# A change to a kernel

A Trainium2 kernel in Tile for eight cores. Each change is traced through the code before it is run; then its result is given, and at the end why.

## The inputs

From the reference program:

~~~python
D_MODEL = 2048
BATCH = 1
SEQ = 512
DEPTH = 1
GRID_W = 64
CTX_LEN = 256
EPS = 1e-6
N_MOD = 6
M_HEADS = 4
M_HEAD_DIM = 256
M_WIDTH = M_HEADS * M_HEAD_DIM
M_CHUNK = 64
M_GATES = 4 * M_HEADS
M_COLS = 4 * M_WIDTH + M_GATES
CV_WIDTH = D_MODEL - M_WIDTH
CV_KSIZE = 31
CV_COLS = 2 * CV_WIDTH
D_MIX = M_WIDTH + CV_WIDTH
N_COLS = M_COLS + CV_COLS
PEER_HEADS = 8
PEER_NKEYS = 128
PEER_EXPERTS = PEER_NKEYS * PEER_NKEYS
PEER_QDIM = 256
PEER_HALF = PEER_QDIM // 2
PEER_TOPK = 16
PEER_BLOCK = 128
kernel_name = 'hybrid_mlstm_conformer_peer_dit'
_drawn_inputs = setup_float32
def setup_float32(seed: int = 0) -> dict:
    key = jax.random.key(0)
    ks = jax.random.split(key, 24)
    D = D_MODEL
    def nrm(k, shape, s):
        return jax.random.normal(k, shape, jnp.float32) * s
    gate_base = jnp.concatenate([jnp.zeros((M_HEADS,), jnp.float32), jnp.linspace(3.0, 6.0, M_HEADS, dtype=jnp.float32),
                                 jnp.zeros((M_HEADS,), jnp.float32), jnp.linspace(3.0, 6.0, M_HEADS, dtype=jnp.float32)])
    return {
        'x': nrm(ks[0], (BATCH, SEQ, D), 1.0),
        'c': nrm(ks[1], (BATCH, D), 1.0),
        'ctx': nrm(ks[2], (BATCH, CTX_LEN, D), 1.0),
        'c_ctx': nrm(ks[3], (D,), 1.0),
        'w_mod': nrm(ks[4], (DEPTH, D, N_MOD * D), 0.5 * D ** -0.5),
        'b_mod': nrm(ks[5], (DEPTH, N_MOD * D), 0.02),
        'g_mix': 1.0 + nrm(ks[6], (DEPTH, D), 0.02),
        'g_ffn': 1.0 + nrm(ks[7], (DEPTH, D), 0.02),
        'w_in': nrm(ks[8], (DEPTH, D, N_COLS), D ** -0.5),
        'b_gate': gate_base + nrm(ks[9], (DEPTH, M_GATES), 0.1),
        'g_mhn': 1.0 + nrm(ks[10], (DEPTH, M_WIDTH), 0.02),
        'conv_w': nrm(ks[11], (DEPTH, CV_KSIZE, CV_WIDTH), CV_KSIZE ** -0.5),
        'conv_b': nrm(ks[12], (DEPTH, CV_WIDTH), 0.02),
        'cn_g': 1.0 + nrm(ks[13], (DEPTH, CV_WIDTH), 0.02),
        'cn_b': nrm(ks[14], (DEPTH, CV_WIDTH), 0.02),
        'w_out': nrm(ks[15], (DEPTH, D_MIX, D), D_MIX ** -0.5),
        'w_query': nrm(ks[16], (DEPTH, D, PEER_HEADS * PEER_QDIM), D ** -0.5),
        'sub_keys': nrm(ks[17], (DEPTH, 2, PEER_NKEYS, PEER_HALF), PEER_HALF ** -0.5),
        'u_emb': nrm(ks[18], (DEPTH, PEER_EXPERTS, D), D ** -0.5),
        'v_emb': nrm(ks[19], (DEPTH, PEER_EXPERTS, D), 1.0),
        'g_final': 1.0 + nrm(ks[20], (D,), 0.02),
    }
def setup_float32(seed=0):
    import zlib
    import numpy as np
    out = dict(_drawn_inputs(seed))
    spreads = {}
    factors = {'g_mix': 3.34,
     'g_mhn': 67.899,
     'conv_b': 4.159,
     'cn_g': 56.284,
     'cn_b': 60.404,
     'g_final': 23.435,
     'g_ffn': 11.752}
    for name, (base, spread) in spreads.items():
        noise = np.random.default_rng([zlib.crc32(name.encode()), seed]).standard_normal(out[name].shape)
        drawn = base * np.exp(spread * noise) if base else spread * noise
        out[name] = __import__('jax').numpy.asarray(drawn.astype(out[name].dtype))
    for name, factor in factors.items():
        out[name] = (out[name] * factor).astype(out[name].dtype)
    return out
def setup_inputs():
    return {k: jnp.asarray(v).astype(jnp.bfloat16) for k, v in setup_float32(0).items()}
~~~

## The kernel

This version passes the check below. Parts that the changes do not touch are left out, as marked.

~~~python
import ml_dtypes
import numpy as np
import concourse.bass as bass
import concourse.tile as tile
from concourse import mybir
from concourse.kernels.custom_comms.mesh import (
    tile_mesh_allgather_device,
    tile_mesh_alltoall_device,
    tile_mesh_einops_device,
)
BF = mybir.dt.bfloat16
F32 = mybir.dt.float32
U32 = mybir.dt.uint32
ACT = mybir.ActivationFunctionType
OP = mybir.AluOpType
GROUPS = [list(range(8))]
EPS = 1e-6
# ... lines 18 to 29 left out
def tables():
# ... lines 31 to 34 left out
    mask = np.zeros((2, 128, 2, 4, 256), np.float32)
    for half in range(2):
        t = half * 256 + np.arange(256)
        for j in range(4):
            ss = s[j][:, None]
# ... lines 40 to 42 left out
def kernel(tc: tile.TileContext, ins: dict, outs: list) -> None:
    nc = tc.nc
    pid = nc.partition_id()
    head = pid // 2
    half = pid % 2
# ... lines 48 to 55 left out
    def ag(o, i, pat, stream=None, **sizes):
        tile_mesh_allgather_device(tc, o, i, pat, sizes=sizes or None, replica_groups=GROUPS, stream=stream)
# ... lines 58 to 60 left out
    with ExitStack() as es:
        cp = es.enter_context(tc.sbuf_pool(name="cp", bufs=1))
        pp = es.enter_context(tc.psum_pool(name="pp", bufs=1))
# ... lines 64 to 68 left out
        def alloc(n, top=False):
# ... lines 70 to 73 left out
            off = h[1] - n if top else h[0]
# ... lines 75 to 89 left out
        def T(shape, dt, name, bufs=1, top=False, off=None):
            n = int(np.prod(shape[1:])) * size_of[dt]
            n = (n + 31) // 32 * 32
            if name not in placed:
                placed[name] = (alloc(n * bufs, top) if off is None else off, n * bufs, off is None)
            return cp.tile(shape, dt, name=name, tag=name, bufs=bufs, offset=placed[name][0])
        def free(*names):
            for x in names:
                off, n, own = placed.pop(x)
                if own:
                    give(off, n)
# ... lines 101 to 107 left out
        def mm(shape=(128, 512), name="mm"):
            return pp.tile(list(shape), F32, name=name, tag="mm", bufs=3)
        def sm(shape=(128, 512), name="sm"):
            return pp.tile(list(shape), F32, name=name, tag="sm", bufs=3)
        def tpb(shape, name="tp"):
            return pp.tile(list(shape), BF, name=name, tag="tp", bufs=2)
        C_GFFN, C_GMHN, C_CB, C_CG, C_CBB, C_BM, C_CW = 0, 2, 4, 5, 6, 7, 15
# ... lines 115 to 119 left out
        def ld256(name, src):
            w = T([128, 16, 256], BF, name)
            return w, nc.sync.dma_start(out=w[:], in_=src)
        def ld128(name, c0):
            w = T([128, 16, 128], BF, name)
            return w, nc.sync.dma_start(out=w[:], in_=w_in[:, :, bass.ds(c0, 128)])
# ... lines 126 to 135 left out
        w_sc1, _ = ld256("wm1", mod_cols(1))
        mhalf = T([128, 8], F32, "mhalf")
# ... lines 138 to 143 left out
        cols = T([128, 46], F32, "cols")
        scol = T([128, 16, 2], F32, "scol")
        SH = T([128, 16, 4], BF, "SH")
        ss = T([128, 6, 2], F32, "ss")
        rt = T([128, 6], F32, "rt")
        xh = T([128, 16, 768], BF, "xh")
        xl = T([128, 16, 768], BF, "xl")
        for nm, n in (("wk", 4096), ("wvg", 4224), ("wq", 8192), ("wca", 4096), ("wcb", 4096), ("wo", 8192)):
            placed[nm] = (alloc(n), n, True)
        xt = T([128, 6, 2048], BF, "xt", top=True)
        def ldx(h):
            hc = slice(h * 1024, h * 1024 + 1024)
            r = [nc.sync.dma_start(out=xt[:, 0:2, hc], in_=ins["ctx"][0][:, hc].rearrange("(a p) c -> p a c", p=128))]
            for a in range(2):
                r.append(nc.sync.dma_start(out=xt[:, 2 + 2 * a : 4 + 2 * a, hc], in_=ins["x"][0][a * 256 : a * 256 + 256, hc].rearrange("(a p) c -> p a c", p=128)))
# ... lines 159 to 162 left out
        nc.gpsimd.memset(mhalf[:], -0.5)
# ... lines 164 to 168 left out
        nc.scalar.activation(sg[:], colsC[:, 0:32], ACT.Sigmoid)
# ... lines 170 to 174 left out
        def mod_own(w, bias, name):
            ps = sm((128, 2, 4), "mod_ps")
            for a in range(2):
                for k in range(16):
                    nc.tensor.matmul(ps[:, a, :], w[:, k, a * 128 : a * 128 + 128], sil[:, :, k], start=(k == 0), stop=(k == 15))
            t = T([128, 2, 2], F32, "modt", bufs=2)
            o = T([128, 2, 2], F32, name)
            nc.vector.tensor_copy(t[:], ps[:, :, 2:4])
            nc.vector.tensor_add(o[:], ps[:, :, 0:2], t[:])
            last[0] = nc.vector.tensor_tensor(o[:], o[:], bias.unsqueeze(2).to_broadcast([128, 2, 2]), op=OP.add)
            return o
        last = [None]
        cps_d = tpb([128, 20], "colsD_ps")
# ... lines 188 to 193 stand in the diff
        def stat(tt, h, eng):
            hc = slice(h * 1024, h * 1024 + 1024)
            if eng == "a":
                junk = T([128, 1024], BF, "junk", top=True)
                nc.scalar.activation(junk[:], xt[:, tt, hc], ACT.Square, accum_out=ss[:, tt, h : h + 1])
            else:
                junkv = T([128, 1024], BF, "junkv", top=True)
                return nc.vector.scalar_tensor_tensor(
                    junkv[:], xt[:, tt, hc], 1.0, xt[:, tt, hc], op0=OP.mult, op1=OP.mult, accum_out=ss[:, tt, h : h + 1]
                )
        for tt in range(6):
            lv = stat(tt, 0, "avaava"[tt]) or (tt and lv)
# ... lines 206 to 208 left out
        gmixb = colsD[:, 0:16].rearrange("p (r a) -> p r a", a=2).unsqueeze(3).to_broadcast([128, 8, 2, 2])
        sc4 = scol[:].rearrange("p (r a) v -> p r a v", a=2)
        nc.vector.tensor_scalar(sc4, scall[:], 1.0, None, op0=OP.add)
        have_sc = nc.vector.tensor_mul(sc4, sc4, gmixb)
        upad = T([128, 8, 94], BF, "upad")
        after(nc.gpsimd.memset(upad[:], 0.0), have_sc)
        after(ldrow(rowsB, 0, 2, ins["g_ffn"][0][bass.ds(pid * 256, 256)], nc.gpsimd), have_sc)
        after(ldrow(rowsB, 2, 2, ins["g_mhn"][0][bass.ds(head * 256, 256)], nc.gpsimd), have_sc)
        after(ldrow(rowsB, 4, 1, ins["conv_b"][0][bass.ds(pid * 128, 128)], nc.gpsimd), have_sc)
        after(ldrow(rowsB, 5, 1, ins["cn_g"][0][bass.ds(pid * 128, 128)], nc.gpsimd), have_sc)
        after(ldrow(rowsB, 6, 1, ins["cn_b"][0][bass.ds(pid * 128, 128)], nc.gpsimd), have_sc)
        for j in range(2, 6):
            after(ldrow(rowsB, 3 + 2 * j, 2, ins["b_mod"][0][bass.ds(pid * 256 + j * 2048, 256)], nc.gpsimd), have_sc)
        after(nc.gpsimd.dma_start(out=rowsB[15:46, :], in_=ins["conv_w"][0][:, bass.ds(pid * 128, 128)]), have_sc)
# ... lines 223 to 225 left out
        GROW = (0, 64, 32, 96)
        for j in range(4):
            after(nc.gpsimd.dma_start(out=bgb[GROW[j] : GROW[j] + 1, :], in_=ins["b_gate"][0:1, bass.ds(head + 4 * j, 1)]), have_sc)
        wgz = T([128, 16, 128], BF, "wgz")
        after(nc.gpsimd.memset(wgz[:], 0.0), have_sc)
        selm = T([64, 2, 128], F32, "selm")
# ... lines 232 to 238 stand in the diff
        nc.sync.dma_start(out=wg[:], in_=w_in[:, :, 4096:4112])
        wvg = T([128, 16, 132], BF, "wvg")
        nc.sync.dma_start(out=wvg[:, :, 0:128], in_=w_in[:, :, bass.ds(pid * 128 + 2048, 128)])
        wq, _ = ld256("wq", w_in[:, :, bass.ds(head * 256, 256)])
        wcb, _ = ld128("wcb", pid * 128 + 5136)
        wca, _ = ld128("wca", pid * 128 + 4112)
        kps = [mm(), mm()]
        xps = {}
        def xpose(k):
            ps = xps[k] = pp.tile([128, 768], BF, name="xps", tag=("tp", "sm")[k % 2], bufs=(2, 3)[k % 2])
            for tt in range(6):
                nc.tensor.transpose(ps[:, tt * 128 : tt * 128 + 128], xt[:, tt, k * 128 : k * 128 + 128], ident[:])
        def xevac(k):
            ps = xps[k]
            for v, sl in ((0, slice(256, 768)), (1, slice(0, 256))):
                nc.scalar.activation(xh[:, k, sl], ps[:, sl], ACT.Copy, scale=scol[:, k, v : v + 1])
            for v, sl in ((0, slice(256, 768)), (1, slice(0, 256))):
                nc.vector.scalar_tensor_tensor(xl[:, k, sl], ps[:, sl], scol[:, k, v : v + 1], xh[:, k, sl], op0=OP.mult, op1=OP.subtract)
        for k in range(4):
            xpose(k)
        for k in range(16):
            xevac(k)
            if k < 12:
                xpose(k + 4)
            for i, xx in enumerate((xh, xl)):
# ... lines 264 to 285 stand in the diff
        def bcast_rows(dst_ps, col):
            nc.tensor.matmul(dst_ps, col.to_broadcast([128, 128]), identf[:], start=True, stop=True)
        for b in range(2):
            rps = sm((128, 3, 128), "rps")
            for j in range(3):
                bcast_rows(rps[:, j, :], rt[:, b * 3 + j : b * 3 + j + 1])
            nc.scalar.copy(Rbc[:, b * 384 : b * 384 + 384], rps[:].rearrange("p a b -> p (a b)"))
# ... lines 293 to 295 left out
        nc.vector.tensor_copy(Ro[:], Rbc[:, bass.ds(256 + half * 256, 256)])
        nc.vector.tensor_scalar(Rq[:], Ro[:], 1.0 / 16, None, op0=OP.mult)
        free("xt", "junk", "junkv", "wm1", "sg", "silf", "scall")
        KT = T([128, 2, 2, 768], BF, "KT")
        QT = T([128, 2, 2, 256], BF, "QT")
        V = T([128, 6, 257], BF, "V")
        after(nc.gpsimd.memset(V[:, :, 256:257], 1.0), have_sc)
        so = T([128, 2, 256], F32, "so")
        acol = T([128, 6, 2], F32, "acol")
        emx = T([128, 2, 2], F32, "emx")
        Mb = T([128, 2, 256], F32, "Mb")
        diag = T([128, 31, 128], BF, "diag")
        mask = T([128, 2, 4, 256], BF, "mask")
        def bias_cols(w, ct, name):
            ps = sm((128, 4), "bps")
            for k in range(16):
                nc.tensor.matmul(ps[:], w[:, k, ct * 128 : ct * 128 + 128], SH[:, k, :], start=(k == 0), stop=(k == 15))
            b = T([128, 2], F32, name)
            tmp = T([128, 2], F32, "btmp", bufs=2)
            nc.vector.tensor_copy(tmp[:], ps[:, 2:4])
            nc.vector.tensor_add(b[:], ps[:, 0:2], tmp[:])
            return b
        def evac_hl(ps, n, R, bias, hi_dst, lo_dst):
            t = T([128, 512], F32, "evt", bufs=3)
            nc.vector.tensor_tensor(t[:, 0:n], ps, R, op=OP.mult)
            nc.scalar.activation(hi_dst, t[:, 0:n], ACT.Identity, bias=bias)
            nc.vector.scalar_tensor_tensor(lo_dst, t[:, 0:n], bias, hi_dst, op0=OP.add, op1=OP.subtract)
        wo, d = ld256("wo", w_in[:, :, bass.ds(head * 256 + 3072, 256)])
        after(d, have_sh)
        w_late = {}
        for j in (2, 4):
            w_late[j], _ = ld256(f"wm{j}", mod_cols(j))
        KTo = T([128, 2, 768], BF, "KTo")
        Vo = T([128, 6, 128], BF, "Vo")
        kb = bias_cols(wk, 0, "kb")
        for v in range(2):
            s0, n = (256, 512) if v == 0 else (0, 256)
            evac_hl(kps[v][:, 0:n], n, Rbc[:, s0 : s0 + n], kb[:, v : v + 1], KTo[:, 0, s0 : s0 + n], KTo[:, 1, s0 : s0 + n])
        kd = dp.tile([8, 128, 2, 768], BF, name="kd", tag="kd")
        ag(kd[:], KTo[:], "R p a t -> S R p a t", "k")
        cps_b = tpb([128, 46], "cols_ps")
        nc.tensor.transpose(cps_b[:], rowsB[:], ident[:46, :46])
        nc.vector.tensor_copy(cols[:], cps_b[:])
        for j in range(31):
            nc.gpsimd.tensor_scalar(diag[:, j, :], ident[:], cols[:, C_CW + j : C_CW + j + 1], None, op0=OP.mult)
        gt = T([128, 6, 128], F32, "gt")
        nc.gpsimd.memset(gt[:], 0.0)
        irow = T([64, 768], F32, "irow")
        frow = T([64, 768], F32, "frow")
        lf = T([64, 768], F32, "lf")
        Bc = T([64, 768], F32, "Bc")
        nc.gpsimd.memset(Bc[:], 0.0)
        Mo = T([64, 256], F32, "Mo")
        exo = T([64, 256], F32, "exo")
        vps = []
        for b in range(2):
            ps = mm((128, 3, 132), "vps")
            vps.append(ps)
            for j in range(3):
                tt = b * 3 + j
                tk = slice(tt * 128, tt * 128 + 128)
                for k in range(16):
                    nc.tensor.matmul(ps[:, j, :], xh[:, k, tk], wvg[:, k, :], start=(k == 0), stop=False)
                for k in range(16):
                    nc.tensor.matmul(ps[:, j, 128:132], xl[:, k, tk], wvg[:, k, 128:132], start=False, stop=(k == 15))
            for j in range(3):
                tt = b * 3 + j
                g4 = gt[:, tt, :].rearrange("p (f d z) -> p d f z", f=2, d=2)[:, :, :, 0]
                nc.vector.tensor_scalar(g4, ps[:, j, 128:132].rearrange("p (d f) -> p d f", d=2), rt[:, tt : tt + 1], None, op0=OP.mult)
        vbc = bias_cols(wvg, 0, "vbc")
        gbc = bias_cols(wgz, 0, "gbc")
        nc.vector.tensor_copy(bgc[:], bgb[:])
        nc.vector.tensor_scalar(gbc[:], gbc[:], bgc[:], None, op0=OP.add)
        vb_ps = sm((128, 2, 128), "vb_ps")
        for v in range(2):
            bcast_rows(vb_ps[:, v, :], vbc[:, v : v + 1])
        vb = T([128, 2, 128], F32, "vb")
        nc.scalar.copy(vb[:], vb_ps[:])
        grs = []
        for b in range(2):
            gr = sm((128, 3, 128), "grow")
# ... lines 377 to 393 stand in the diff
        for r in range(2):
            dkt = nc.sync.dma_start(out=KT[:, :, r, :], in_=kd[bass.ds(head * 2 + r, 1), :, :, :].rearrange("o p a t -> (o p) a t"))
        vd = dp.tile([8, 128, 6, 128], BF, name="vd", tag="vd")
        ag(vd[:], Vo[:], "R p a e -> S R p a e", "k2")
        for r in range(2):
            dv = nc.sync.dma_start(out=V[:, :, r * 128 : r * 128 + 128], in_=vd[bass.ds(head * 2 + r, 1), :, :, :].rearrange("o p a e -> (o p) a e"))
        nc.vector.scalar_tensor_tensor(lf[:], frow[:], 0.0, lf[:], op0=OP.min, op1=OP.subtract)
        def scan(dst, src, o0, o1):
            nc.vector.tensor_tensor_scan(dst[0:1, :], src[0:1, :], src[0:1, :], 0.0, op0=o0, op1=o1)
            a, b = slice(0, 256), slice(256, 768)
            nc.vector.tensor_tensor_scan(
                dst[32:33, a][:, ::-1], src[32:33, a][:, ::-1], src[32:33, a][:, ::-1], 0.0, op0=o0, op1=o1
            )
            nc.vector.tensor_tensor_scan(
# ... lines 408 to 428 stand in the diff
            ps = mm()
            for k in range(16):
                nc.tensor.matmul(ps[:], w[:, k, :], xh[:, k, 256:768], start=(k == 0), stop=(k == 15))
            t = T([128, 512], F32, "evt", bufs=3)
            nc.vector.tensor_tensor(t[:], ps[:], Rbc[:, 256:768], op=OP.mult)
            if nm == "cb1":
                nc.scalar.activation(t[:], t[:], ACT.Sigmoid, bias=cb[:, 0:1])
            tabs.append((t, cb))
        nc.vector.scalar_tensor_tensor(
            upad[:, :, 15:79], tabs[1][0][:].rearrange("p (a b) -> p a b", a=8), tabs[1][1][:, 0:1],
            tabs[0][0][:].rearrange("p (a b) -> p a b", a=8), op0=OP.add, op1=OP.mult,
        )
        acol_ps = sm((128, 6, 2), "acol_ps")
        for tt in range(6):
            nc.tensor.matmul(acol_ps[:, tt, :], irow[:, tt * 128 : tt * 128 + 128], selm[:, :, 0], start=True, stop=True)
        nc.vector.tensor_copy(acol[:], acol_ps[:])
        ecol_ps = sm((128, 2, 2), "ecol_ps")
        for t2 in range(2):
            nc.tensor.matmul(ecol_ps[:, t2, :], exo[:, t2 * 128 : t2 * 128 + 128], selm[:, :, 0], start=True, stop=True)
        Mb_ps = sm((128, 2, 256), "Mb_ps")
        for d in range(2):
            nc.tensor.matmul(Mb_ps[:, d, :], selm[:, d, :], Mo[:], start=True, stop=True)
        nc.vector.tensor_copy(Mb[:], Mb_ps[:])
        cps = mm(name="cps")
# ... lines 453 to 462 stand in the diff
        uT_off = alloc(64 * 1024)
        un_off = alloc(12 * 1024)
        w_late[5], _ = ld256("wm5", mod_cols(5))
        xo = T([128, 4, 256], BF, "xo")
        nc.sync.dma_start(out=xo[:], in_=ins["x"][0][:, bass.ds(pid * 256, 256)].rearrange("(a p) c -> p a c", p=128))
# ... lines 468 to 483 stand in the diff
                    for k in range(8):
                        nc.tensor.transpose(ps[:, k, :], un[:, (kk * 8 + k) * 128 : (kk * 8 + k + 1) * 128], ident[:])
                    if kk == 0:
                        nc.vector.tensor_copy(uT[:, 0:8, :], ps[:])
# ... lines 488 to 493 stand in the diff
            for k in range(16):
                nc.tensor.matmul(ps[:, 0:256], wo[:, k, ct * 128 : ct * 128 + 128], xh[:, k, own], start=(k == 0), stop=(k == 15))
            t = T([128, 512], F32, "evt", bufs=3)
# ... lines 497 to 505 stand in the diff
                    nc.scalar.activation(W[:, d, st, :], Mb[:, d, :], ACT.Exp, scale=-1.0, bias=acol[:, st, d : d + 1])
                else:
                    nc.vector.scalar_tensor_tensor(
                        W[:, d, st, :], Mb[:, d, :], acol[:, st, d : d + 1], mask[:, d, st - 2, :], op0=OP.subtract, op1=OP.max
                    )
                    nc.scalar.activation(W[:, d, st, :], W[:, d, st, :], ACT.Exp, scale=-1.0)
        y = T([128, 2, 512], F32, "y")
        cbias = cols[:, C_CB : C_CB + 1]
        nc.scalar.activation(y[:, 0, :], cps[:], ACT.Identity, bias=cbias)
        nc.scalar.activation(y[:, 1, :], cps[:], ACT.Square, bias=cbias)
        for st in range(6):
            ps = mm()
            i = 0
            for a, b in ((0, 0), (1, 0), (0, 1)):
                for dt in range(2):
                    nc.tensor.matmul(ps[:, 0:256], KT[:, a, dt, st * 128 : st * 128 + 128], QT[:, b, dt, :], start=(i == 0), stop=(i == 5))
                    i += 1
            nc.scalar.copy(Ssb[:, st, :], ps[:, 0:256])
        cst_ps = sm((128, 2, 4), "cst_ps")
# ... lines 525 to 529 left out
        csta = T([128, 8, 8], F32, "csta")
        ag(csta[:], csto[:], "R p f -> S p R f", "c")
        nps = {}
        def numer(d):
            for t2 in range(2):
                ps = nps[d, t2] = mm((128, 257), "nps")
                for st in range(6):
                    nc.tensor.matmul(ps[:], Pb[:, d, st, t2 * 128 : t2 * 128 + 128], V[:, st, :], start=(st == 0), stop=(st == 5))
                nc.scalar.copy(num[d][:, t2, :], ps[:])
        for d in range(2):
            for st in range(6):
# ... lines 541 to 550 stand in the diff
        nc.vector.tensor_tensor(dinv[:], dinv[:], emx[:].rearrange("p t d -> p d t"), op=OP.max)
        nc.vector.reciprocal(dinv[:], dinv[:])
        hss = T([128, 2], F32, "hss")
        hfs = []
        for t2 in range(2):
            hf = T([128, 256], F32, "hf", bufs=2)
            nc.vector.tensor_scalar(hf[:], num[0][:, t2, 0:256], dinv[:, 0, t2 : t2 + 1], None, op0=OP.mult)
            nc.vector.scalar_tensor_tensor(hf[:], num[1][:, t2, 0:256], dinv[:, 1, t2 : t2 + 1], hf[:], op0=OP.mult, op1=OP.add)
            hj = T([128, 256], BF, "hj", bufs=2)
            nc.scalar.activation(hj[:], hf[:], ACT.Square, accum_out=hss[:, t2 : t2 + 1])
# ... lines 561 to 575 stand in the diff
            hn = T([128, 256], BF, "hn", bufs=2)
            nc.vector.tensor_scalar(hn[:], hfs[t2][:], hss[:, t2 : t2 + 1], None, op0=OP.mult)
            for et in range(2):
                nc.tensor.transpose(hT_ps[:, et, t2 * 128 : t2 * 128 + 128], hn[:, et * 128 : et * 128 + 128], ident[:])
        for et in range(2):
# ... lines 581 to 603 stand in the diff
        xd = T([128, 2, 512], BF, "xd")
        for ct in range(2):
            ps = tpb([128, 512], "xo_ps")
            for tt in range(4):
                nc.tensor.transpose(ps[:, tt * 128 : tt * 128 + 128], xo[:, tt, ct * 128 : ct * 128 + 128], ident[:])
            nc.vector.tensor_copy(xd[:, ct, :], ps[:])
        skT = T([128, 2, 128], BF, "skT")
        sk_ps = tpb([128, 2, 128], "sk_ps")
        for q in range(2):
            nc.tensor.transpose(sk_ps[:, q, :], skn[:, q, :], ident[:])
# ... lines 614 to 620 stand in the diff
            ps = mm()
            for kt in range(16):
                if kt < 8:
                    h, et = kt // 2, kt % 2
                    rhs = mall[:, 2 * h : 2 * h + 2, et, :]
                else:
                    rhs = cvall[:, kt - 8, :]
                nc.tensor.matmul(ps[:], wout[:, kt, ct * 128 : ct * 128 + 128], rhs, start=(kt == 0), stop=(kt == 15))
            nc.vector.scalar_tensor_tensor(x1T[:, ct, :], ps[:], m_ga1[:, ct, 0:1], xd[:, ct, :], op0=OP.mult, op1=OP.add)
            sq = T([128, 512], BF, "sq", bufs=2)
            nc.scalar.activation(sq[:], x1T[:, ct, :], ACT.Square)
            if ct == 1:
                fill(1)
            for tt in range(4):
                nc.tensor.matmul(sq2_ps[:, ct, tt : tt + 1], sq[:, tt * 128 : tt * 128 + 128], ones_b[:], start=True, stop=True)
        sqo = T([128, 8], F32, "sqo")
        nc.vector.tensor_copy(sqo[:], sq2_ps[:].rearrange("p a b -> p (a b)"))
        sqa = T([128, 16, 4], F32, "sqa")
        ag(sqa[:].rearrange("p (r c) t -> p r (c t)", r=8), sqo[:], "R p f -> S p R f", "h")
        fill(2)
        r2 = T([128, 4], F32, "r2")
        nc.vector.tensor_reduce(r2[:], sqa[:].rearrange("p r t -> p t r"), axis=mybir.AxisListType.X, op=OP.add)
        nc.vector.tensor_scalar(r2[:], r2[:], 1.0 / 2048, EPS, op0=OP.mult, op1=OP.add)
        nc.gpsimd.tensor_tensor(r2[:], r2[:], mhalf[:, 0:4], op=OP.pow)
        r2_ps = sm((128, 4, 128), "r2_ps")
        for tt in range(4):
            bcast_rows(r2_ps[:, tt, :], r2[:, tt : tt + 1])
        free("y", "csto", "csta", "cst", "crs", "cvT", "xo")
        h2 = T([128, 2, 8, 512], BF, "h2")
        for ct in range(2):
            t = T([128, 512], F32, "h2t", bufs=2)
            h2o = T([128, 512], BF, "h2o", bufs=2)
            nc.vector.tensor_tensor(t[:], x1T[:, ct, :], r2_ps[:].rearrange("p a b -> p (a b)"), op=OP.mult)
            nc.scalar.activation(h2o[:], t[:], ACT.Identity, scale=gs2[:, ct : ct + 1], bias=m_sh2[:, ct, 0:1])
            ag(h2[:, ct, :, :], h2o[:], "R p t -> S p R t", f"h{ct}")
        fill(5)
        free("xd", "wout", "mall", "cvall")
        gact = T([128, 16, 512], BF, "gact")
        G = [T([128, 8, 16, 16], BF, f"G{tt}") for tt in range(4)]
        def h2k(j):
            return h2[:, j // 8, j % 8, :]
# ... lines 662 to 672 stand in the diff
        gao = T([16, 256], F32, "gao")
        def x1_exchange():
            for tt in range(4):
                ps = sm((128, 256), "x1ps")
                for ct in range(2):
                    nc.tensor.transpose(ps[:, ct * 128 : ct * 128 + 128], x1T[:, ct, tt * 128 : tt * 128 + 128], identf[:])
                nc.scalar.copy(x1t[:, tt, :], ps[:])
            a2a(x1o[:], x1t[:], "R (S t) a f -> S (R t) a f", "c")
            ga_ps = sm((16, 2, 128), "ga_ps")
            for a in range(2):
                nc.tensor.matmul(ga_ps[:, a, :], m_ga2[:, a, 0:1].to_broadcast([128, 16]), identf[:], start=True, stop=True)
            nc.scalar.copy(gao[:], ga_ps[:].rearrange("p a b -> p (a b)"))
            ag(ga2[:], gao[:], "R t f -> S (R t) f", "c")
        free("wq2", "h2t", "h2o", "sq")
# ... lines 687 to 691 left out
        gsrc = ins["g_final"][:].rearrange("(g f) -> g f", g=8)
        for g in range(8):
            nc.sync.dma_start(out=gfb[g * 16 : g * 16 + 16, :], in_=gsrc[g : g + 1, :].to_broadcast([16, 256]))
        give(un_off, 12 * 1024)
# ... lines 696 to 699 left out
        def scores(tt):
            ps = sm((128, 2, 128), "s_ps")
            for q in range(2):
                nc.tensor.matmul(ps[:, q, :], qT[:, q, tt * 128 : tt * 128 + 128], skT[:, q, :], start=True, stop=True)
            nc.scalar.copy(s4[:, tt, :, :], ps[:])
        def topk(tt):
# ... lines 706 to 713 left out
            nc.vector.tensor_scalar(nm[:], top[:, :, 0], -1.0, None, op0=OP.mult)
            E = T([128, 128], BF, "E", bufs=2)
            nc.scalar.activation(E[:], s[:, 1, :], ACT.Exp, bias=nm[:, 1:2])
            w1 = T([128, 16], F32, "w1", bufs=2)
            nc.scalar.activation(w1[:], top[:, 0, :], ACT.Exp, bias=nm[:, 0:1])
            cand = T([128, 16, 16], F32, "cand", bufs=2)
            t2b = top[:, 1, :].unsqueeze(1).to_broadcast([128, 16, 16])
            nc.vector.tensor_tensor(cand[:], top[:, 0, :].unsqueeze(2).to_broadcast([128, 16, 16]), t2b, op=OP.add)
# ... lines 722 to 744 left out
            nc.vector.tensor_scalar(w1b[:], w1[:], Z[:], None, op0=OP.mult)
            Ew = T([128, 16, 128], BF, "Ew", bufs=2)
            nc.gpsimd.tensor_tensor(
                Ew[:], E[:].unsqueeze(1).to_broadcast([128, 16, 128]), w1b[:].unsqueeze(2).to_broadcast([128, 16, 128]), op=OP.mult
            )
            Q = T([128, 16, 128], BF, "Q", bufs=2)
            nc.vector.tensor_tensor(
                Q[:], s[:, 1, :].unsqueeze(1).to_broadcast([128, 16, 128]), thr[:].unsqueeze(2).to_broadcast([128, 16, 128]), op=OP.is_ge
            )
            nc.vector.tensor_tensor(Q[:], Q[:], Ew[:], op=OP.mult)
            Qr = T([128, 16, 128], BF, "Qr", bufs=2)
            a2a(Qr[:], Q[:], "R (S t) a j -> S (R a) t j", "q")
            st_[tt] = [ixf, Qr]
        def index_exchange(tt):
            scT_ps = sm((16, 128), "scT_ps")
            nc.tensor.transpose(scT_ps[:], st_[tt][0][:], identf[:])
            scT = T([16, 128], BF, "scT", bufs=2)
            nc.scalar.copy(scT[:], scT_ps[:])
            sr = T([128, 16], BF, "sr", bufs=2)
            a2a(sr[:], scT[:].rearrange("p (s t) -> p s t", s=8), "R a S t -> S (R a) t", "q")
            st_[tt].append(sr)
        def onehot(tt):
            P1 = T([128, 16, 128], BF, "P1", bufs=2)
            nc.vector.tensor_tensor(
                P1[:], iota[:].unsqueeze(1).to_broadcast([128, 16, 128]), st_[tt][2][:].unsqueeze(2).to_broadcast([128, 16, 128]), op=OP.is_equal
            )
            st_[tt].append(P1)
        def gates_out(tt):
            _, Qr, _, P1 = st_[tt]
            Gs = T([128, 8, 16, 16], BF, "Gs")
            for g in range(4):
                ps = sm((128, 4, 128), "g_ps")
# ... lines 777 to 782 left out
                else:
                    nc.scalar.copy(dst, src)
            a2a(G[tt][:].rearrange("p r i t -> p r (i t)"), Gs[:].rearrange("p s i t -> p s (i t)"), "R p S f -> S p R f", "g")
        v_e = ins["v_emb"][0].rearrange("(i p) d -> p i d", p=128)
        vts = {}
        def ffn1(i):
            fill(i + 1 - len(uts))
            ps = mm()
# ... lines 791 to 800 stand in the diff
        plan = {
            0: [x1_exchange], 2: [lambda: index_exchange(0)], 3: [lambda: topk(1)], 4: [lambda: onehot(0)],
            5: [lambda: index_exchange(1)], 6: [lambda: gates_out(0), lambda: topk(2), lambda: onehot(1)],
            8: [lambda: index_exchange(2)], 9: [lambda: gates_out(1), lambda: topk(3), lambda: onehot(2)],
# ... lines 805 to 810 left out
        free("qT", "s4", "sw", "cand", "cw", "Q", "Ew", "h2", "x1T", "x1t")
        fin = {}
        def finish(tt):
# ... lines 814 to 819 left out
            nc.vector.scalar_tensor_tensor(fj[:], yf[:], 1.0, yf[:], op0=OP.mult, op1=OP.mult, accum_out=fss[:])
            fps = sm((128, 1), "fps")
            nc.tensor.matmul(fps[:], blk[:], fss[:], start=True, stop=True)
            fr = T([128, 1], F32, "fr", bufs=2)
            nc.vector.tensor_scalar(fr[:], fps[:], 1.0 / 2048, EPS, op0=OP.mult, op1=OP.add)
            nc.gpsimd.tensor_tensor(fr[:], fr[:], mhalf[:, 0:1], op=OP.pow)
            ob = T([128, 256], BF, "obf", bufs=2)
            nc.vector.scalar_tensor_tensor(ob[:], yf[:], fr[:], gfb[:], op0=OP.mult, op1=OP.mult)
            oa = T([128, 2048], BF, "oa", bufs=2)
            ag(oa[:].rearrange("p (g f) -> p g f", g=8), ob[:], "R (g t) f -> S (R t) g f", "o", t=16)
            nc.sync.dma_start(out=out[tt * 128 : tt * 128 + 128, :], in_=oa[:])
        acts = {}
        def make_act(tt, groups):
            if tt not in acts:
                acts[tt] = T([128, 16, 128], BF, "act", bufs=2)
            for g in groups:
                gi = slice(4 * g, 4 * g + 4)
                nc.vector.tensor_tensor(
                    acts[tt][:, gi, :].rearrange("p i (r t) -> p i r t", r=8),
                    gact[:, gi, tt * 128 : tt * 128 + 128].rearrange("p i (r t) -> p i r t", r=8),
                    G[tt][:, :, gi, :].rearrange("p r i t -> p i r t"), op=OP.mult,
# ... lines 841 to 843 left out
        for tt in range(4):
            rs = T([128, 256], BF, "rs", bufs=2)
            for c in range(4):
                po = T([128, 2, 256], BF, "po", bufs=4)
                ps = mm()
# ... lines 849 to 862 left out
~~~

## The check

Each version is built for the chip and then run in the instruction-level simulator with its race detector on. The run must end, and the outputs must be finite and agree with the reference within bounds. A version can fail by a data race, a semaphore race, a deadlock, NaN or inf, wrong values, a read of memory that it has not written, or a refusal by the build. The simulator fills memory that was never written with NaN and refuses most reads of bytes that still belong to an earlier tile. Tile gives a tile its slot at its first write; tiles of one tag take their slots in the order in which the code first writes them, while other ready work may be reordered; a deadlock over slots is found when the kernel is built. The race detector takes semaphore waits and drains, with what follows from them, as order. Queue order serves between TensorE's matmuls and transposes, except in the row-tile case below; on another engine it does not order a compute instruction's write after an earlier compute instruction's read, whatever the distance. It also counts as data races, when nothing orders them, two engines on one PSUM bank and 32-partition quadrant, reads included; two matmuls from different row tiles of one tiling mode into one bank and quadrant; and two Pool instructions in which different Q7 cores both read or both write the same 16 partitions, the cores being counted from each operand's start partition. A wait on an engine's compute instruction covers its earlier compute instructions. Most reads of SBUF or PSUM bytes last written under another tensor's name are refused, padding included.

## Change 1, to the kernel above

~~~diff
--- before.py
+++ after.py
@@ -188,6 +188,7 @@
         nc.tensor.transpose(cps_d[:], rowsD[:], ident[:20, :20])
         nc.vector.tensor_copy(colsD[:], cps_d[:])
         m_sc1 = mod_own(w_sc1, colsD[:, 18:20], "m_sc1")
+        wk, d = ld128("wk", pid * 128 + 1024)
         xh1 = ldx(1)
         scall = T([128, 8, 2, 2], F32, "scall")
         ag(scall[:], m_sc1[:], "R p c v -> S p R c v", "a")
@@ -232,7 +233,6 @@
         after(nc.gpsimd.memset(selm[:], 0.0), have_sc)
         for d in range(2):
             after(nc.gpsimd.memset(selm[32 * d : 32 * d + 1, d, :], 1.0), have_sc)
-        wk, d = ld128("wk", pid * 128 + 1024)
         placed["wm0"] = (alloc(8192, True), 8192, True)
         w_sh1, _ = ld256("wm0", mod_cols(0))
         wg = T([128, 16, 16], BF, "wg")
@@ -264,22 +264,19 @@
                 for v in range(2):
                     s0, n = (256, 512) if v == 0 else (0, 256)
                     nc.tensor.matmul(kps[v][:, 0:n], wk[:, k, :], xx[:, k, s0 : s0 + n], start=(k == 0 and i == 0), stop=(k == 15 and i == 1))
+            if 4 <= k < 10:
+                stat(k - 4, 1, "av"[k % 2])
             if k == 3:
                 m_sh1 = mod_own(w_sh1, colsD[:, 16:18], "m_sh1")
                 shall = T([128, 8, 2, 2], F32, "shall")
                 ag(shall[:], m_sh1[:], "R p c v -> S p R c v", "a")
-        if True:
-            for tt in range(6):
-                stat(tt, 1, "av"[tt % 2])
-            if True:
-                nc.vector.tensor_add(rt[:], ss[:, :, 0], ss[:, :, 1])
-                nc.vector.tensor_scalar(rt[:], rt[:], 1.0 / 2048, EPS, op0=OP.mult, op1=OP.add)
-                nc.gpsimd.tensor_tensor(rt[:], rt[:], mhalf[:, 0:6], op=OP.pow)
-            if True:
-                wg4 = wg[:].rearrange("p k (j h) -> p k j h", h=4)[:, :, :, bass.ds(head, 1)]
-                nc.vector.tensor_copy(wvg[:, :, 128:132].unsqueeze(3), wg4)
-                for j in range(4):
-                    nc.gpsimd.tensor_copy(wgz[:, :, GROW[j] : GROW[j] + 1], wvg[:, :, 128 + j : 129 + j])
+        nc.vector.tensor_add(rt[:], ss[:, :, 0], ss[:, :, 1])
+        nc.vector.tensor_scalar(rt[:], rt[:], 1.0 / 2048, EPS, op0=OP.mult, op1=OP.add)
+        nc.gpsimd.tensor_tensor(rt[:], rt[:], mhalf[:, 0:6], op=OP.pow)
+        wg4 = wg[:].rearrange("p k (j h) -> p k j h", h=4)[:, :, :, bass.ds(head, 1)]
+        nc.vector.tensor_copy(wvg[:, :, 128:132].unsqueeze(3), wg4)
+        for j in range(4):
+            nc.gpsimd.tensor_copy(wgz[:, :, GROW[j] : GROW[j] + 1], wvg[:, :, 128 + j : 129 + j])
         Rbc = T([128, 768], F32, "Rbc")
         Ro = T([128, 256], F32, "Ro")
         Rq = T([128, 256], F32, "Rq")
@@ -377,17 +374,33 @@
             for j in range(3):
                 nc.tensor.transpose(gr[:, j, :], gt[:, b * 3 + j, :], identf[:])
             grs.append(gr[:].rearrange("p a b -> p (a b)"))
+        own = bass.ds(256 + half * 256, 256)
+        qst = []
+        def qproj(ct):
+            qb = bias_cols(wq, ct, f"qb{ct}")
+            nc.vector.tensor_scalar(qb[:], qb[:], 1.0 / 16, None, op0=OP.mult)
+            ps = mm()
+            for i in range(32):
+                k, xx = i // 2, (xh, xl)[i % 2]
+                nc.tensor.matmul(ps[:, 0:256], wq[:, k, ct * 128 : ct * 128 + 128], xx[:, k, own], start=(i == 0), stop=(i == 31))
+            qst.append((ps, qb))
+        def qevac(ct):
+            ps, qb = qst[ct]
+            evac_hl(ps[:, 0:256], 256, Rq[:], qb[:, 0:1], QT[:, 0, ct, :], QT[:, 1, ct, :])
         segs = ((0, 0, 256, 1), (0, 256, 384, 0), (1, 0, 384, 0))
         for b, c0, c1, v in segs:
             nc.scalar.activation(frow[:, b * 384 + c0 : b * 384 + c1], grs[b][64:128, c0:c1], ACT.Identity, bias=gbc[64:128, v : v + 1])
         nc.scalar.activation(lf[:], frow[:], ACT.Abs)
         nc.scalar.activation(lf[:], lf[:], ACT.Exp, scale=-1.0)
-        nc.scalar.activation(lf[:], lf[:], ACT.Ln, bias=1.0)
         for b, c0, c1, v in segs:
             nc.vector.tensor_scalar(irow[:, b * 384 + c0 : b * 384 + c1], grs[b][0:64, c0:c1], gbc[0:64, v : v + 1], None, op0=OP.add)
+        qproj(0)
         for tt in range(6):
             v = 1 if tt < 2 else 0
             vin = nc.vector.scalar_tensor_tensor(Vo[:, tt, :], vps[tt // 3][:, tt % 3, 0:128], rt[:, tt : tt + 1], vb[:, v, :], op0=OP.mult, op1=OP.add)
+        qevac(0)
+        nc.scalar.activation(lf[:], lf[:], ACT.Ln, bias=1.0)
+        qproj(1)
         w_late[3], d = ld256("wm3", mod_cols(3))
         after(d, vin)
         nc.sync.dma_start(out=mask[:], in_=t_mask[bass.ds(half, 1), :, :].rearrange("o p (d j t) -> (o p) d j t", d=2, j=4))
@@ -408,21 +421,11 @@
                 dst[32:33, b][:, ::-1], src[32:33, b][:, ::-1], src[32:33, b][:, ::-1], dst[32:33, 0:1], op0=o0, op1=o1
             )
         scan(Bc, lf, OP.add, OP.bypass)
-        own = bass.ds(256 + half * 256, 256)
-        qev = []
-        for ct in range(2):
-            qb = bias_cols(wq, ct, f"qb{ct}")
-            nc.vector.tensor_scalar(qb[:], qb[:], 1.0 / 16, None, op0=OP.mult)
-            ps = mm()
-            for i in range(32):
-                k, xx = i // 2, (xh, xl)[i % 2]
-                nc.tensor.matmul(ps[:, 0:256], wq[:, k, ct * 128 : ct * 128 + 128], xx[:, k, own], start=(i == 0), stop=(i == 31))
-            if ct == 0:
-                nc.vector.tensor_sub(irow[:], irow[:], Bc[:])
-                scan(frow, irow, OP.max, OP.max)
-                nc.vector.tensor_copy(Mo[:], frow[:, bass.ds(256 + half * 256, 256)])
-                nc.vector.tensor_add(exo[:], Mo[:], Bc[:, bass.ds(256 + half * 256, 256)])
-            evac_hl(ps[:, 0:256], 256, Rq[:], qb[:, 0:1], QT[:, 0, ct, :], QT[:, 1, ct, :])
+        qevac(1)
+        nc.vector.tensor_sub(irow[:], irow[:], Bc[:])
+        scan(frow, irow, OP.max, OP.max)
+        nc.vector.tensor_copy(Mo[:], frow[:, bass.ds(256 + half * 256, 256)])
+        nc.vector.tensor_add(exo[:], Mo[:], Bc[:, bass.ds(256 + half * 256, 256)])
         tabs = []
         for w, nm in ((wcb, "cb1"), (wca, "cb0")):
             cb = bias_cols(w, 0, nm)
@@ -453,10 +456,6 @@
         for j in range(31):
             nc.tensor.matmul(cps[:].rearrange("p (a b) -> p a b", a=8), diag[:, j, :], upad[:, :, j : j + 64], start=(j == 0), stop=(j == 30))
         nc.scalar.activation(emx[:], ecol_ps[:], ACT.Exp, scale=-1.0)
-        m_ga1 = mod_own(w_late[2], cols[:, C_BM : C_BM + 2], "m_ga1")
-        m_sc2 = mod_own(w_late[4], cols[:, C_BM + 4 : C_BM + 6], "m_sc2")
-        m_sh2 = mod_own(w_late[3], cols[:, C_BM + 2 : C_BM + 4], "m_sh2")
-        free("wm2", "wm3", "wm4")
         free("wm0", "m_sh1", "wk", "wvg", "wg", "wgz", "KTo", "Vo", "gt", "frow", "lf", "Bc", "vb")
         free("irow", "Mo", "exo", "selm", "Rq", "Rbc", "xl", "wq", "wca", "wcb")
         give(placed["xh"][0], placed["xh"][1])
@@ -468,16 +467,21 @@
         skn = T([128, 2, 128], BF, "skn")
         nc.sync.dma_start(out=skn[:], in_=ins["sub_keys"][0].rearrange("q n d -> n q d"))
         wout, _ = ld256("wout", ins["w_out"][0].rearrange("(k p) c -> p k c", p=128))
-        wq2, _ = ld256("wq2", ins["w_query"][0].rearrange("(k p) c -> p k c", p=128))
         u_e = ins["u_emb"][0]
         uts = []
+        uns = []
+        def fetch():
+            i = len(uns)
+            if i < 16:
+                un = T([128, 2048], BF, "un", bufs=3, off=un_off)
+                nc.sync.dma_start(out=un[:], in_=u_e[i * 128 : i * 128 + 128, :])
+                uns.append(un)
         def fill(n):
             for _ in range(n):
                 i = len(uts)
                 if i == 16:
                     return
-                un = T([128, 2048], BF, "un", bufs=3, off=un_off)
-                nc.sync.dma_start(out=un[:], in_=u_e[i * 128 : i * 128 + 128, :])
+                un = uns[i]
                 uT = T([128, 16, 128], BF, f"uT{i}", off=uT_off + i * 4096)
                 for kk in range(2):
                     ps = tpb([128, 8, 128])
@@ -488,6 +492,9 @@
                     else:
                         nc.scalar.copy(uT[:, 8:16, :], ps[:])
                 uts.append(uT)
+                fetch()
+        for _ in range(3):
+            fetch()
         def oproj(ct):
             ob = bias_cols(wo, ct, f"ob{ct}")
             ps = mm()
@@ -497,9 +504,9 @@
             nc.vector.tensor_tensor(t[:, 0:256], ps[:, 0:256], Ro[:], op=OP.mult)
             nc.scalar.activation(so[:, ct, :], t[:, 0:256], ACT.Sigmoid, bias=ob[:, 0:1])
         num = [T([128, 2, 257], F32, f"num{d}") for d in range(2)]
-        W = T([128, 2, 6, 256], F32, "W")
-        Ssb = T([128, 6, 256], F32, "Ssb")
-        Pb = T([128, 2, 6, 256], BF, "Pb")
+        W = T([128, 2, 6, 256], F32, "W", off=uT_off + 48 * 1024)
+        Ssb = T([128, 6, 256], F32, "Ssb", off=uT_off + 42 * 1024)
+        Pb = T([128, 2, 6, 256], BF, "Pb", off=uT_off + 36 * 1024)
         for st in (2, 0, 1, 3, 4, 5):
             for d in range(2):
                 if st < 2:
@@ -541,10 +548,34 @@
                 nc.vector.tensor_mul(Pb[:, d, st, :], Ssb[:, st, :], W[:, d, st, :])
         oproj(0)
         numer(0)
+        cst = T([128, 8], F32, "cst")
+        nc.vector.tensor_reduce(cst[:], csta[:].rearrange("p r f -> p f r"), axis=mybir.AxisListType.X, op=OP.add)
+        nc.vector.tensor_scalar(cst[:], cst[:], 1.0 / 1024, None, op0=OP.mult)
+        cmu = cst[:, 0:4]
+        crs = T([128, 4], F32, "crs")
+        nc.vector.tensor_mul(crs[:], cmu, cmu)
+        nc.vector.tensor_sub(crs[:], cst[:, 4:8], crs[:])
+        nc.vector.tensor_scalar(crs[:], crs[:], 0.0, EPS, op0=OP.max, op1=OP.add)
+        nc.gpsimd.tensor_tensor(crs[:], crs[:], mhalf[:, 0:4], op=OP.pow)
         oproj(1)
+        cb_ps = [sm((128, 4, 128), "cb_ps") for _ in range(2)]
+        for tt in range(4):
+            bcast_rows(cb_ps[0][:, tt, :], cst[:, tt : tt + 1])
+        for tt in range(4):
+            bcast_rows(cb_ps[1][:, tt, :], crs[:, tt : tt + 1])
         numer(1)
+        nc.vector.tensor_tensor(y[:, 0, :], y[:, 0, :], cb_ps[0][:].rearrange("p a b -> p (a b)"), op=OP.subtract)
+        nc.vector.tensor_tensor(y[:, 0, :], y[:, 0, :], cb_ps[1][:].rearrange("p a b -> p (a b)"), op=OP.mult)
+        nc.scalar.activation(y[:, 1, :], y[:, 0, :], ACT.Sigmoid, scale=cols[:, C_CG : C_CG + 1], bias=cols[:, C_CBB : C_CBB + 1])
+        nc.vector.tensor_scalar(y[:, 0, :], y[:, 0, :], cols[:, C_CG : C_CG + 1], cols[:, C_CBB : C_CBB + 1], op0=OP.mult, op1=OP.add)
+        cvT = T([128, 512], BF, "cvT")
+        nc.vector.tensor_mul(cvT[:], y[:, 0, :], y[:, 1, :])
         placed.pop("xh")
         free("wo", "Ro", "evt")
+        free("W", "Ssb", "Pb", "KT", "QT", "mask", "diag", "Mb", "upad")
+        mall = T([128, 8, 2, 256], BF, "mall")
+        cvall = T([128, 8, 512], BF, "cvall")
+        ag(cvall[:], cvT[:], "R p t -> S p R t", "c")
         dinv = T([128, 2, 2], F32, "dinv")
         for d in range(2):
             nc.scalar.activation(dinv[:, d, :], num[d][:, :, 256], ACT.Abs)
@@ -561,15 +592,11 @@
             hfs.append(hf)
         nc.vector.tensor_scalar(hss[:], hss[:], 1.0 / 256, EPS, op0=OP.mult, op1=OP.add)
         nc.gpsimd.tensor_tensor(hss[:], hss[:], mhalf[:, 0:2], op=OP.pow)
-        cst = T([128, 8], F32, "cst")
-        nc.vector.tensor_reduce(cst[:], csta[:].rearrange("p r f -> p f r"), axis=mybir.AxisListType.X, op=OP.add)
-        nc.vector.tensor_scalar(cst[:], cst[:], 1.0 / 1024, None, op0=OP.mult)
-        cmu = cst[:, 0:4]
-        crs = T([128, 4], F32, "crs")
-        nc.vector.tensor_mul(crs[:], cmu, cmu)
-        nc.vector.tensor_sub(crs[:], cst[:, 4:8], crs[:])
-        nc.vector.tensor_scalar(crs[:], crs[:], 0.0, EPS, op0=OP.max, op1=OP.add)
-        nc.gpsimd.tensor_tensor(crs[:], crs[:], mhalf[:, 0:4], op=OP.pow)
+        m_ga1 = mod_own(w_late[2], cols[:, C_BM : C_BM + 2], "m_ga1")
+        m_sc2 = mod_own(w_late[4], cols[:, C_BM + 4 : C_BM + 6], "m_sc2")
+        m_sh2 = mod_own(w_late[3], cols[:, C_BM + 2 : C_BM + 4], "m_sh2")
+        m_ga2 = mod_own(w_late[5], cols[:, C_BM + 6 : C_BM + 8], "m_ga2")
+        free("wm2", "wm3", "wm4")
         hT_ps = tpb([128, 2, 256], "hT_ps")
         mT = T([128, 2, 256], BF, "mT")
         for t2 in range(2):
@@ -581,23 +608,8 @@
             nc.vector.scalar_tensor_tensor(
                 mT[:, et, :], hT_ps[:, et, :], cols[:, C_GMHN + et : C_GMHN + et + 1], so[:, et, :], op0=OP.mult, op1=OP.mult
             )
-        free("W", "Ssb", "Pb", "KT", "QT", "mask")
-        mall = T([128, 8, 2, 256], BF, "mall")
-        cvall = T([128, 8, 512], BF, "cvall")
         ag(mall[:], mT[:], "R p e t -> S p R e t", "m")
-        cb_ps = [sm((128, 4, 128), "cb_ps") for _ in range(2)]
-        for tt in range(4):
-            bcast_rows(cb_ps[0][:, tt, :], cst[:, tt : tt + 1])
-        for tt in range(4):
-            bcast_rows(cb_ps[1][:, tt, :], crs[:, tt : tt + 1])
-        nc.vector.tensor_tensor(y[:, 0, :], y[:, 0, :], cb_ps[0][:].rearrange("p a b -> p (a b)"), op=OP.subtract)
-        nc.vector.tensor_tensor(y[:, 0, :], y[:, 0, :], cb_ps[1][:].rearrange("p a b -> p (a b)"), op=OP.mult)
-        nc.scalar.activation(y[:, 1, :], y[:, 0, :], ACT.Sigmoid, scale=cols[:, C_CG : C_CG + 1], bias=cols[:, C_CBB : C_CBB + 1])
-        nc.vector.tensor_scalar(y[:, 0, :], y[:, 0, :], cols[:, C_CG : C_CG + 1], cols[:, C_CBB : C_CBB + 1], op0=OP.mult, op1=OP.add)
-        cvT = T([128, 512], BF, "cvT")
-        nc.vector.tensor_mul(cvT[:], y[:, 0, :], y[:, 1, :])
-        ag(cvall[:], cvT[:], "R p t -> S p R t", "c")
-        m_ga2 = mod_own(w_late[5], cols[:, C_BM + 6 : C_BM + 8], "m_ga2")
+        wq2, _ = ld256("wq2", ins["w_query"][0].rearrange("(k p) c -> p k c", p=128))
         gs2 = T([128, 2], F32, "gs2")
         nc.vector.scalar_tensor_tensor(gs2[:], m_sc2[:, :, 0], 1.0, cols[:, C_GFFN : C_GFFN + 2], op0=OP.add, op1=OP.mult)
         free("wm5")
@@ -614,7 +626,7 @@
         nc.vector.tensor_copy(skT[:], sk_ps[:])
         fill(3)
         free("num0", "num1", "dinv", "hss", "hf", "hj", "hn", "mT")
-        free("V", "so", "upad", "Mb", "diag")
+        free("V", "so")
         x1T = T([128, 2, 512], F32, "x1T")
         sq2_ps = sm((128, 2, 4), "sq2_ps")
         for ct in range(2):
@@ -662,11 +674,13 @@
         def kof(j):
             return (j % 8) * 2 + j // 8
         qT = T([128, 2, 512], BF, "qT")
+        qps = [mm(name="qps"), mm(name="qps")]
+        for hf_ in range(2):
+            for q in (1, 0):
+                for j in range(hf_ * 8, hf_ * 8 + 8):
+                    nc.tensor.matmul(qps[q][:], wq2[:, kof(j), q * 128 : q * 128 + 128], h2k(j), start=(j == 0), stop=(j == 15))
         for q in (1, 0):
-            ps = mm(name="qps")
-            for j in range(16):
-                nc.tensor.matmul(ps[:], wq2[:, kof(j), q * 128 : q * 128 + 128], h2k(j), start=(j == 0), stop=(j == 15))
-            nc.scalar.copy(qT[:, q, :], ps[:])
+            nc.scalar.copy(qT[:, q, :], qps[q][:])
         ga2 = T([128, 256], F32, "ga2")
         x1o = T([128, 4, 256], F32, "x1o")
         x1t = T([128, 4, 256], F32, "x1t")
@@ -791,10 +805,12 @@
             for j in range(16):
                 nc.tensor.matmul(ps[:], uts[i][:, kof(j), :], h2k(j), start=(j == 0), stop=(j == 15))
             nc.scalar.activation(gact[:, i, :], ps[:], ACT.Gelu)
-            if i % 2:
-                v2 = T([128, 2, 2048], BF, f"v{i - 1}", off=uT_off + (i - 1) * 4096)
-                nc.sync.dma_start(out=v2[:], in_=v_e[:, i - 1 : i + 1, :])
-                vts[i - 1], vts[i] = v2[:, 0, :], v2[:, 1, :]
+            if len(uns) == 16 and i % 2:
+                while len(vts) <= i:
+                    a = len(vts)
+                    v2 = T([128, 2, 2048], BF, f"v{a}", off=uT_off + a * 4096)
+                    nc.sync.dma_start(out=v2[:], in_=v_e[:, a : a + 2, :])
+                    vts[a], vts[a + 1] = v2[:, 0, :], v2[:, 1, :]
         for tt in range(4):
             scores(tt)
         topk(0)
~~~

### Trace

1. Hunks in the diff's order.
   - The `wk` load moves ahead of `xh1 = ldx(1)`.
   - `stat(tt, 1, ..)` moves into the k loop; the `rt` and `wgz` code is unindented.
   - `qproj` (mm and sm banks, `wq`, `xh`, `xl`) and `qevac` are split, around the `Vo` evacuation, the `Ln` and the scans.
   - `mod_own` for `m_ga1`, `m_sc2`, `m_sh2`, `m_ga2` moves after the `hss` pow, with its free of `wm2`, `wm3`, `wm4`.
   - `wq2` loads later; `un` gets a prefetch list, `fetch()`.
   - `W`, `Ssb`, `Pb` sit at fixed offsets inside the `uT` region.
   - The conv-norm block, `mall`, `cvall` and the "c" allgather move ahead of `dinv`; `diag`, `Mb`, `upad` are freed there.
   - `qps` becomes two interleaved mm tiles.
   - The v loads become a catch-up loop.

2. `wk`: its place is reserved by the `for nm, n in (("wk", 4096), ...)` loop, which stands before the moved line. Bytes: 16*128*2 = 4096. The old `d` from this load was not read in the printed lines before its next assignment. This closes.

3. `stat(k - 4, 1, "av"[k % 2])`: k=4 gives tt 0 on ScalarE, k=5 tt 1 on VectorE, k=9 tt 5 on VectorE. That is the old parity, and all six columns `ss[:, 0:6, 1]` are written before `tensor_add(rt[:], ss[:, :, 0], ss[:, :, 1])`. It reads `xt` and writes `junk`/`junkv`, all freed later at `free("xt", "junk", "junkv", ..)`. No PSUM is touched, so the `xps` rotation through tp and sm is undisturbed.

4. Can the mm ring (3 slots) stall with `qproj(0)` ahead of `Vo`? First writes run kps0 (s0), kps1 (s1), vps0 (s2), vps1 (s0, after the first K evacuation), q0 (s1, after the second), q1 (s2, after vps0). `Vo` for tt 0..2 and the `rt`-scaled gate reads are the readers of vps0, and they stand before `qproj(1)`. Then cb1 takes s0 after vps1, and cb0 takes s1 after `qevac(0)`. `cps` takes s2 after `qevac(1)`, which precedes it. No cycle forms.

5. The sm ring: `grs` holds two slots. Their readers, the `frow` activations and the `irow` adds, all stand before `qproj(0)`. The `bps` tile takes the third slot after `vb_ps`, whose `nc.scalar.copy(vb[:], ..)` is earlier. The `bps` of `qproj(1)` reuses a `grow` slot whose readers are done in program order.

6. Values in the split. `Rq` is written before `KT` is allocated, so it precedes `qevac`. `own` is now defined earlier and holds the same expression. `lf` goes Abs, Exp, then Ln after `qevac(0)`, and its consumer `scalar_tensor_tensor(lf[:], frow[:], 0.0, lf[:], ..)` still follows. `frow` is overwritten by `scan(frow, irow, ..)` only after that. The `evt` ring of 3 serves k0, k1, q0, q1, cb1, cb0; the pair kept in `tabs` fits.

7. Do `W`, `Ssb`, `Pb` land on live `xh`? `oproj` still reads `xh[:, k, own]` after they are written, while `give(placed["xh"][0], ..)` has already returned its space. Consecutive allocations are `xh` 24576, `xl` 24576, `wk` 4096, `wvg` 4224, `wq` 8192, `wca` 4096, `wcb` 4096, then `wo`, which stays. The free run is 73856 bytes starting at `xh`, and `alloc(64 * 1024)` takes its start if `off = h[0]` picks this hole (the hole choice is partly left out). Then `xh` covers 0..24K, `xl` 24..48K, `wk` 48..52K, `wvg` up to 56.125K, `wq` up to 64.125K.

8. `Pb`: 2*6*256*2 = 6144, at 36..42K. `Ssb`: 6*256*4 = 6144, at 42..48K. `W`: 12288, at 48..60K. The three abut without overlap and start above 24K, so they cover `xl`, `wk`, `wvg`, `wq` only. Last readers of these are `qproj(1)` and earlier projections, all traced before the first `W` write, and Tile orders a reuse of bytes after the old tile's accesses. `xh` is not hit.

9. Does a `uT` overwrite them too early? 36K is `uT9`, 59K is inside `uT14`. The first printed `fill` is `fill(3)` after `skT`, past `numer(1)`, the last reader of `Pb`. `free` on an `off=` entry returns nothing, since `own` is False, so the 64K region is not handed out twice.

10. `un`: 3 slots of 4096 in 12K. Three `fetch()` calls write un0..un2. `fill` reads `uns[i]` and then fetches i+3, so un3 reuses un0's slot after its 16 transposes. `fetch` stops at 16, and `uns[15]` exists at fill 15 because the fetch of fill 12 made it. Its 12K cannot lie in the 8320 bytes left after `uT`, so `xh` is safe. `give(un_off, ..)` stands where it stood; fills in the left-out lines decide how many are pending, so nothing can be concluded there.

11. Conv block: `cst` reads `csta` after its allgather; `cb_ps` takes two sm slots after the `oproj(1)` `bps`, and both are read by VectorE before the next `mod_ps`. The pow operands are SBUF on GpSimd, legal. `y[:, 1, :]` is overwritten after the Square's statistics use, in order. `mall` and `cvall` are 8192 each: `KT`+`QT` is 8192, `Mb`+`diag`+`mask` is 14080, and `wo` adds 8192. `diag`, `upad` and `Mb` have had their readers by then. The allgather on stream "c" follows the `csta` one on the same stream in every core.

12. Holding `wm2..wm4` longer costs 24K, but `W`, `Ssb`, `Pb` leave 24K and `wq2` defers 8K. `wq2` is written before the `qps` loop. `m_ga2` is computed before `free("wm5")`; `m_sc2` before `gs2`.

13. `qps`: two banks, one group each; j=0 starts and j=15 stops for each q, and the pair order is (q1 0..7, q0 0..7, q1 8..15, q0 8..15). The groups share no bank, so the Trainium skill's rule that `first_mm` clears only its own bank's bits keeps them apart.

14. v loop: at i=1, a=0 gives `vts[0]`, `vts[1]`; at i=15 `len(vts)` reaches 16. Even if it is held back until `uns` is 16, it is caught up at i=15. Each v pair covers `uT` a and a+1, with a+1 <= i, already read by `ffn1`.

15. The riskiest access is the `W`/`Ssb`/`Pb` aliasing while `xh` is live; the offsets 36K and up against the 24576 bytes of `xh` close it. Residual doubt rests on fragmentation for `un_off` and on left-out fills. No fault was found; a pass is expected.

Verdict before the run: it passes the check (chance of passing: 82 in 100).

### Result

The version deadlocked.

~~~text
concourse.bass_interp.DeadlockException: Deadlock detected!
Tile cand_2139 (needed by I-2140, InstTensorTensor from kernel.py::735) is waiting for a slot of tag 'cand' (without tag= or offset=, a tile's tag is its name) of pool 'cp' (bufs=2); live tiles on the bytes of that tag's free slots: un_2001.
Tile x1ps_2206 (needed by I-2207, InstMatmult from kernel.py::692) is waiting for a slot of tag 'sm' of pool 'pp' (bufs=3); all of that tag's slots are held by x1ps_2194, x1ps_2198, x1ps_2202.
If the tiles on a line above must be live at the same time, raise bufs= for their tag or give some of them another tag.
If tiles on the same bytes must be live at the same time, give one of them other bytes, for example with offset= or a larger ring window.
Core 0, ins I-2143, InstMax from kernel.py::739 deadlocked waiting for instruction I-2140, InstTensorTensor from kernel.py::735 to complete in instruction I-2143
Core 0, ins I-2144, InstMatchReplace from kernel.py::740 deadlocked waiting for instruction I-2140, InstTensorTensor from kernel.py::735 to complete in instruction I-2144
Core 0, ins I-2144, InstMatchReplace from kernel.py::740 deadlocked waiting for instruction I-2143, InstMax from kernel.py::739 to complete in instruction I-2144
Core 0, ins I-2145, InstMax from kernel.py::741 deadlocked waiting for instruction I-2144, InstMatchReplace from kernel.py::740 to complete in instruction I-2145
Core 0, ins I-2147, InstTensorScalarPtr from kernel.py::743 deadlocked waiting for instruction I-2143, InstMax from kernel.py::739 to complete in instruction I-2147
Core 0, ins I-2147, InstTensorScalarPtr from kernel.py::743 deadlocked waiting for instruction I-2145, InstMax from kernel.py::741 to start in instruction I-2147
Core 0, ins I-2150, InstActivation from kernel.py::746 deadlocked waiting for instruction I-2143, InstMax from kernel.py::739 to complete in instruction I-2150
[cut]
~~~

## Trying a fix

The cut message says that `cand_2139` waits for bytes held by `un_2001`. The printed fills before `give(un_off, 12 * 1024)` are 3 + 1 + 2 + 5 = 11. Three initial fetches and one per fill reach un0..un13, so un11..un13 are live when their 12 KiB is given away; `un_2001` is likely one of them. Their transposes stand in `ffn1(11)` to `ffn1(13)`, after `topk(0)`, whose `cand` takes those bytes: a cycle. The full `sm` ring at `x1ps_2206` is likely its consequence. The trailing `fetch()` in `fill` set it off. One repair is to leave no unread `un` at the give. Stopping prefetch at 11 and fetching later blocks on demand restores the tail's old order; dropping the give could exhaust SBUF.

~~~diff
--- before.py
+++ after.py
@@ -471,7 +471,7 @@
         uts = []
         uns = []
-        def fetch():
+        def fetch(end=11):
             i = len(uns)
-            if i < 16:
+            if i < end:
                 un = T([128, 2048], BF, "un", bufs=3, off=un_off)
                 nc.sync.dma_start(out=un[:], in_=u_e[i * 128 : i * 128 + 128, :])
@@ -482,4 +482,6 @@
                 if i == 16:
                     return
+                if i == len(uns):
+                    fetch(16)
                 un = uns[i]
                 uT = T([128, 16, 128], BF, f"uT{i}", off=uT_off + i * 4096)
~~~

All eleven prefetched blocks are transposed before the give, so `cand` waits only for work traced before it. Blocks 11 to 15 are written where the passing kernel wrote them, after `topk(3)`. `len(uns)` now reaches 16 in `ffn1(15)`, where the catch-up loop creates every v pair. The risk is a second fault hidden by this build deadlock, since other tiles have moved in SBUF; left-out plan entries may also overlap the `un` bytes. Chance of passing: 75 in 100.

The patched version passed the check.

The run confirms that holding back the last five blocks removes the deadlock; it does not show that `un_2001` is one of un11..un13, or that the `sm` stall follows from it. The patched version was not run on a chip. The patch cures the fault and gives up prefetch for blocks 11 to 15; all v pairs wait for `ffn1(15)`. That blocks 11 to 15 come after `topk(3)` rests on left-out lines. Moving the `give` later is another place, if space allows.

## Why change 1 failed

The rule is that of placed tiles that overlap: their first writes keep program order, and each waits for the last use of the tiles written earlier on its bytes. A reader of the earlier tile that must itself wait for work held up by the later tile closes a cycle. Being traced later is not enough alone, since other ready work may be reordered. The messages shown do not say which wait holds the pending transposes back.

In the first kernel each `un` was allocated and transposed within one `fill`, so none was pending at the `give`. The blocks left for `ffn1` were first written there.

On a chip. The build stops while the instructions are being ordered, so no program exists and nothing reaches a chip.

The trace in hindsight. Step 10 went wrong. It says "`give(un_off, ..)` stands where it stood; fills in the left-out lines decide how many are pending, so nothing can be concluded there", and the trace goes on to a pass. It treated an unchanged `give` as still sound, though the change altered what is live at that point.

Step 14 has a false clause that did no harm. At i=1 `len(uns)` is 14 by the printed fills, so no v pair is made there; `len(uns)` reaches 16 in `ffn1(12)`, and the catch-up starts at i=13.

The printed lines gave enough for a strong suspicion. `fill(i + 1 - len(uts))` in `ffn1` shows that blocks could be expected to remain, and `topk(0)` stands before the loop that would read them.

Step 9's remark that `free` returns nothing for an `off=` entry covers `W`, `Ssb` and `Pb`, but not the explicit `give`. Step 15 then chose their aliasing as the riskiest access and left `un` as residual doubt. The patched version keeps the offsets of `W`, `Ssb` and `Pb` and passes, so steps 7 and 8 picked out no fault there.

To carry over. When a load is prefetched ahead of its reader into a manually placed ring, count the loaded but unread tiles at the line that gives the ring's bytes away. Then check whether their readers are traced after the first tile that may take those bytes, and whether they can be held up by work that waits for it.
